# A change to a kernel

A Trainium2 kernel in raw Bass. Each change is traced through the code before it is run; then its result is given, and at the end why.

## The inputs

From the reference program:

~~~python
D_MODEL = 1024
BATCH = 1
SEQ = 512
DEPTH = 2
DEC_BATCH = 8
DEC_SEQ = 8
PAST_LEN = 1024
PAGE_SIZE = 128
HEAD_DIM = 64
SWA_WIDTH = D_MODEL // 2
N_Q_HEADS = SWA_WIDTH // HEAD_DIM
N_KV_HEADS = 2
Q_PER_KV = N_Q_HEADS // N_KV_HEADS
KV_WIDTH = N_KV_HEADS * HEAD_DIM
WINDOW = 128
ROPE_THETA = 500000.0
ROT_DIM = HEAD_DIM // 4
POOL_WINDOWS = (2, 4, 8, 16)
N_POOL_GROUPS = 4
POOL_WIDTH = D_MODEL // 4
POOL_GROUP = POOL_WIDTH // N_POOL_GROUPS
POOL_STATE = max(POOL_WINDOWS) - 1
N_MEM = 256
N_X_HEADS = 4
X_WIDTH = N_X_HEADS * HEAD_DIM
N_BRANCH = 3
IN_COLS = POOL_WIDTH + SWA_WIDTH + 2 * KV_WIDTH + X_WIDTH + N_BRANCH * D_MODEL
SPLITS = (POOL_WIDTH,
          POOL_WIDTH + SWA_WIDTH,
          POOL_WIDTH + SWA_WIDTH + KV_WIDTH,
          POOL_WIDTH + SWA_WIDTH + 2 * KV_WIDTH,
          POOL_WIDTH + SWA_WIDTH + 2 * KV_WIDTH + X_WIDTH)
D_FF = 256 * math.ceil(8 * D_MODEL / 3 / 256)
ALPHA = (2 * DEPTH) ** 0.25
BETA = (8 * DEPTH) ** -0.25
~~~

The reference program's inputs, by name, type and shape:

~~~text
x_prompt: float32 [1, 512, 1024]
x_sample: float32 [8, 8, 1024]
cache_swa_k: float32 [2, 8, 128, 2, 64]
cache_swa_v: float32 [2, 8, 128, 2, 64]
state_pool: float32 [2, 8, 15, 256]
cache_mem_k: float32 [2, 8, 256, 4, 64]
cache_mem_v: float32 [2, 8, 256, 4, 64]
mem_prompt: float32 [1, 256, 1024]
w_mem_k: float32 [2, 1024, 256]
w_mem_v: float32 [2, 1024, 256]
ffn1_w_gate: float32 [2, 1024, 2816]
ffn1_w_up: float32 [2, 1024, 2816]
ffn1_w_down: float32 [2, 2816, 1024]
ln1_g: float32 [2, 1024]
ln1_b: float32 [2, 1024]
w_in: float32 [2, 1024, 4352]
pool_mix: float32 [2, 4, 64, 64]
pool_scale: float32 [2, 256]
attn_sink: float32 [2, 8]
w_br_pool: float32 [2, 256, 1024]
w_br_swa: float32 [2, 512, 1024]
w_br_cross: float32 [2, 256, 1024]
w_o: float32 [2, 1024, 1024]
ln2_g: float32 [2, 1024]
ln2_b: float32 [2, 1024]
ffn2_w_gate: float32 [2, 1024, 2816]
ffn2_w_up: float32 [2, 1024, 2816]
ffn2_w_down: float32 [2, 2816, 1024]
ln3_g: float32 [2, 1024]
ln3_b: float32 [2, 1024]
~~~

## The kernel

This version passes the check below. Parts that the changes do not touch are left out, as marked.

~~~python
from contextlib import ExitStack
import concourse.bass as bass
from concourse import mybir
F32 = mybir.dt.float32
F32R = mybir.dt.float32r
ALU = mybir.AluOpType
ACT = mybir.ActivationFunctionType
AX = mybir.AxisListType
L = 2
P = 128
D = 1024
KC = D // P
KP = KC // 2
T_PROMPT = 512
DEC_B, DEC_T = 8, 8
T = T_PROMPT + DEC_B * DEC_T
TH = T // 2
D_FF = 2816
FC = D_FF // P
HD = 64
WIN = 128
# ... lines 22 to 31 left out
PAIR_MEM = 4
Q_IN = 0
Q_GATES = 5
Q_MERGE = 11
Q_WO = 21
PAIRS = 25
# ... lines 38 to 40 left out
PARTS = [(0, 1, 2), (3, 4, 5), (6, 7, 8)]
LAST = (9, 10)
SEQ = []
# ... lines 44 to 47 left out
FU = len(SEQ)
# ... lines 49 to 51 left out
EXTRA = 7
HEAD_SLOT = [(EXTRA, 4, 5, 6), (0, 2, 1, 3), (EXTRA, 4, 5, 6)]
TAIL_SLOT = [(EXTRA, 0, 2, 1, 3, 4, 5, 6), (4, EXTRA, 5, 6, 0, 2, 1, 3)]
# ... lines 55 to 80 left out
HEAD_QUARTER = (0, 2, 3, 1)
SUM = ("P5", "P6", "P7", "P3")
FORM = {"P1": 0, "P2": 1, "P3": 2, "P5": 3, "P7": 4, "P6": 5, "P4": 6}
H_FORM = {"P1": 0, "P5": 1, "P2": 2, "P6": 3, "P3": 4, "P7": 5, "P4": 6}
# ... lines 85 to 118 left out
def build(nc, wblk, wg, wd, wt_d, x0, mem0, cst_d, par_d, mks_d, mvs_d, kcs_d, vcs_d, sps_d,
          y_out, kT_out, v_out, poolp_out, pools_out, mk_out, mv_out, kc_out, vc_out):
    with ExitStack() as ctx:
        def sb(name, shape, dt=F32):
            return ctx.enter_context(nc.sbuf_tensor(name, [P] + shape, dt))
        def sem(name):
            return ctx.enter_context(nc.semaphore(name))
# ... lines 126 to 131 left out
        XT, WA, WB, HT, SCR = 4 * 7 * 4 * TH * 2, 24576, 28672, 3 * 7 * 4 * TH * 2, 14 * 4 * TH
# ... lines 133 to 136 left out
        o_xt, o_wa, o_wb, o_ht, o_scr = (sum(sizes[:i]) for i in range(5))
        def at(name, off, shape, dt=F32):
            return nc.alloc_sbuf_tensor_at(name, [P] + shape, dt, offset=base + off)
        xth, xtl = at("xth", o_xt, [KP, 7, TH], F32R), at("xtl", o_xt + XT // 2, [KP, 7, TH], F32R)
        xh, xl = at("xh", o_xt, [KC, T], F32R), at("xl", o_xt + KC * T * 4, [KC, T], F32R)
# ... lines 142 to 150 left out
        rawB = at("rawB", o_wb + 12288, [2048])
        fraw = [rawA, rawB]
        raw = rawA[:, :].rearrange("p (s n) -> p s n", s=2)
        wh = hiA[:, :].rearrange("p (s n) -> p s n", s=2)
        wl = loA[:, :].rearrange("p (s n) -> p s n", s=2)
        yh, yl = at("yh", o_wb, [KC, T], F32R), at("yl", o_wb + KC * T * 4, [KC, T], F32R)
        x_tail = [at("xh_tail", o_xt + 3 * TH * 4, [512], F32R), at("xl_tail", o_xt + XT // 2 + 3 * TH * 4, [512], F32R)]
        x_head = [[at(f"{n}_head{f}", o_ht + (0 if f else 16384) + 2048 * i, [512], F32R)
                   for i, n in enumerate(("wh", "wl"))] for f in range(2)]
        xbh, xbl = at("xbh", o_ht + HT - KP * TH * 4, [KP, TH], F32R), at("xbl", o_wb + 20480, [KP, TH], F32R)
        hth, htl = at("hth", o_ht, [3, 7, TH], F32R), at("htl", o_ht + HT // 2, [3, 7, TH], F32R)
        MB = o_ht + 8192
        assert o_wb + 2 * KC * T * 4 == MB
        mgh, mgl = at("mgh", MB, [KC * T], F32R), at("mgl", MB + KC * T * 4, [KC * T], F32R)
# ... lines 165 to 170 stand in the diff
        parts = {}
        for name, n in (("q", 4 * T), ("k", T), ("v", 5 * P), ("xq", 2 * T), ("xpp", 2 * XP_P),
                        ("prob0", 4 * 256), ("prob1", 4 * 256), ("pt", 2 * 512), ("qbd", DEC_B * 64),
                        ("xbd", 2 * DEC_B * 32)):
            parts[name] = at(name, off, [n])
            off += (n * 4 + 31) // 32 * 32
        assert off <= o_ht + HT
# ... lines 178 to 188 left out
        hf = at("hf", o_scr, [8, TH])
        u2, u3, c11, c12, c22 = (at(n, o_scr + (8 + i) * TH * 4, [TH])
# ... lines 191 to 193 left out
        lnsum = at("lnsum", o_scr + 12 * TH * 4, [T])
# ... lines 195 to 197 left out
        assert o_mem + 4 * N_MEM * 4 <= o_scr + SCR
        pair = [ctx.enter_context(nc.psum_tensor(f"pair{i}", [P, 2, 512], F32)) for i in range(2)]
        S = ctx.enter_context(nc.psum_tensor("S", [P, 2, 512], F32))
        TP = ctx.enter_context(nc.psum_tensor("TP", [P, 2, 512], F32))
        al = [pair[0][:, r, 0:TH] for r in range(2)]
        de = [pair[1][:, r, 0:TH] for r in range(2)]
        ep = S[:, 0, 0:TH]
        fa, fs3, fs1 = S[:, 1, :], TP[:, 0, :], TP[:, 1, :]
# ... lines 206 to 212 stand in the diff
            return ap.rearrange("p (h t) -> p h t", h=2)
# ... lines 214 to 219 stand in the diff
        stored, final_out = sem("stored"), sem("final_out")
        w_hi, w_lo = sem("w_hi"), sem("w_lo")
        f_hi, f_lo, f_lo_p = sem("f_hi"), sem("f_lo"), sem("f_lo_p")
        f_a21, f_sum = sem("f_a21"), sem("f_sum")
        blk_done, f_done = sem("blk_done"), sem("f_done")
        ep_set, p1_copied = sem("ep_set"), sem("p1_copied")
        al_act, al_dve, al_free = sem("al_act"), sem("al_dve"), sem("al_free")
        de_read, de_free, ep_free = sem("de_read"), sem("de_free"), sem("ep_free")
        c11_silu, c12_silu = sem("c11_silu"), sem("c12_silu")
        h_ready, h_hi, h_lo = sem("h_ready"), sem("h_hi"), sem("h_lo")
        xf_hi, xf_lo, xf_full = sem("xf_hi"), sem("xf_lo"), sem("xf_full")
        xt_sums, xt_hi, xt_lo = sem("xt_sums"), sem("xt_hi"), sem("xt_lo")
        head_silu, head_out, tail_add = sem("head_silu"), sem("head_out"), sem("tail_add")
        pair_free = [sem("pair_free0"), sem("pair_free1")]
        s_free, t_free = sem("s_free"), sem("t_free")
        x_hi = sem("x_hi")
        x_lo, x_lo_p = sem("x_lo"), sem("x_lo_p")
# ... lines 237 to 243 stand in the diff
        scores_done, max_ready, exp_done, prob_ready = sem("scores_done"), sem("max_ready"), sem("exp_done"), sem("prob_ready")
        tr_done, pv_done, y_hi = sem("tr_done"), sem("pv_done"), sem("y_hi")
        diff_ready, mix_done = sem("diff_ready"), sem("mix_done")
        merge_sum, merge_hi, merge_ready = sem("merge_sum"), sem("merge_hi"), sem("merge_ready")
        small_set = sem("small_set")
        block = ctx.enter_context(nc.Block())
        def pq(l, off):
            return l * PAIRS + (PAIR_MEM + off)
# ... lines 252 to 257 left out
        def done(fb, *what):
            return fb * len(RUN) + RUN_AT[what]
# ... lines 260 to 277 left out
        def tail_count(fb, w, h):
            return fb * KC + h * (KC // 2) + w + 1
# ... lines 280 to 311 left out
        def x_split(l, h, c):
            mine, s = (BY_POOL, x_lo_p) if c in BY_POOL else (BY_DVE, x_lo)
            return s, l * 2 * len(mine) + h * len(mine) + mine.index(c) + 1
        def x_full_count(l):
            return (l + 1) * 2 * len(BY_DVE)
        def xf_full_count(l, n, h, c):
            return (2 * l + n - 1) * 2 * KC + h * KC + c + 1
        def squares(c):
            return (hf[:, 1, :], hf[:, 3, :], hf[:, 5, :], hf[:, 6, :], u2[:, :], u3[:, :], c11[:, :], c22[:, :])[c]
        def square_sum_count(l, n, h, c):
# ... lines 322 to 327 stand in the diff
            if kind == "swa_sample":
                if t is S:
# ... lines 330 to 356 left out
            return WIN if group[0] == "swa" and group[1] == 0 else 0
        @block.sync
# ... lines 359 to 367 stand in the diff
            def swap_rows(l, i):
                sp.wait_ge(pair_free[i % 2], n_use(l, Q_IN + i // 2) + 2)
# ... lines 370 to 376 left out
            def load_unit(l, f, u):
                fb = l * 2 + f
                if 2 <= u < HEADS + 2:
                    sp.wait_ge(f_lo_p, lo_p_count(fb, "H", u - 2, 3))
                elif u >= 2:
                    sp.wait_ge(f_lo_p, lo_p_count(fb, u - 2, "P4"))
# ... lines 383 to 390 stand in the diff
                    src, n = wt_d[fb * 2 + u - FU], 4 * 512
                elif SEQ[u][0] == "G":
                    src, n = wg[fb * FC + SEQ[u][1]], 4 * P * KP
                else:
                    src, n = wd[(fb * len(PARTS) + SEQ[u][1]) * 4 + SEQ[u][2]], 4 * P * pairs_of(SEQ[u])
                sp.dma_start(fraw[u % 2][:, 0:n], src).then_inc(fraw_in[u % 2], 16)
            for s in range(2):
                sp.dma_start(mem[:, 4 * s:4 * s + 4, :], mem0[:, 4 * s:4 * s + 4, :]).then_inc(mem_in[s], 16)
                sp.dma_start(raw[:, s, :], wblk[s]).then_inc(raw_in[s], 16)
            load_pair(1)
            sp.dma_start(x[:, :, :], x0).then_inc(x_in, 16)
# ... lines 402 to 409 stand in the diff
            for l in range(L):
                sp.dma_start(mk_out[l], mtmp[:, l, 0:2 * N_MEM]).then_inc(mem_out, 16)
                sp.dma_start(mv_out[l], mtmp[:, l, 2 * N_MEM:]).then_inc(mem_out, 16)
            for l in range(L):
                for u in range(2, LOADS):
                    load_unit(l, 0, u)
                    if u == 6 and l > 0:
                        sp.wait_ge(xf_full, xf_full_count(l - 1, 2, 1, KC - 1))
                        sp.dma_start(par[:, :], par_d[l]).then_inc(par_in, 16)
                    if u == 8:
                        src = kcs_d[l].rearrange("p (b k) -> p b k", b=DEC_B)[:, :, DEC_T:WIN]
                        sp.dma_start(kc_out[l], src).then_inc(stored, 16)
                        sp.dma_start(vc_out[l], vcs_d[l, DEC_T:WIN, :]).then_inc(stored, 16)
                sp.wait_ge(f_done, done(2 * l, FU - 1, "P3"))
# ... lines 424 to 433 left out
                sp.wait_ge(blk_done, pq(l, 0) * 2 + 2)
# ... lines 435 to 450 left out
                sp.wait_ge(pair_free[0], n_use(l, Q_IN + 4) + 2)
                sp.wait_ge(pair_free[1], n_use(l, Q_IN + 4) + 2)
# ... lines 453 to 457 left out
                for i in range(10, PAIRS):
                    load_pair(pq(l, i))
                for u in range(LOADS):
                    load_unit(l, 1, u)
# ... lines 462 to 471 stand in the diff
            act.sem_inc(pair_free[0], 1)
            act.sem_inc(pair_free[1], 1)
# ... lines 474 to 485 stand in the diff
                if prod in QUARTER:
                    act.wait_ge(fraw_in[u % 2], load_count(fb, u))
                    src = quarter(u, prod, n)
                else:
                    which = {"P5": 0, "P7": 0, "P6": 1, "P3": 2}[prod]
                    act.wait_ge(f_sum, sum_count(fb, u, which))
                    src = sum_bank(prod, n)
                nc.scalar.activation(slot((hiA, hiB), prod, n), src, ACT.Copy).then_inc(f_hi, 1)
            def fill_head(fb, g, q):
                l, f = fb // 2, fb % 2
                s = HEAD_SLOT[g][q]
                if g == 2:
                    act.wait_ge(f_done, done(fb, "H", 0, q // 2, 1))
                elif fb == 0:
                    if s == EXTRA:
                        act.wait_ge(mem_ready, 2)
                    elif s < 4:
                        act.wait_ge(blk_done, 2 * PAIR_MEM)
                elif f == 1:
                    act.wait_ge(blk_done, 2 * pq(l, PAIRS) - 1 + s // 2 if s < 4 else 2 * pq(l, Q_WO))
                elif s == EXTRA:
                    act.wait_ge(f_done, done(fb - 1, SEQ.index(("D", 2, 3)), "P3"))
                else:
                    act.wait_ge(f_done, done(fb - 1, "T", TAIL_SLOT[1].index(s), 1))
                act.wait_ge(fraw_in[g % 2], load_count(fb, g))
                src = fraw[g % 2][:, HEAD_QUARTER[q] * 512:HEAD_QUARTER[q] * 512 + 512]
                nc.scalar.activation(head_slot(f, 0, g, q), src, ACT.Copy).then_inc(f_hi, 1)
# ... lines 513 to 669 left out
            def square(l, n, h):
                for c in range(KC):
                    act.wait_ge(cent, norm_count(l, n, h, c))
                    nc.scalar.activation(squares(c), x[:, c, half(h)], ACT.Square).then_inc(sq_ready, 1)
# ... lines 674 to 687 left out
            def finish_x(l, n, h, c):
                act.wait_ge(normed, norm_count(l, n, h, c))
                if 2 * l + n < 2 * L:
                    act.wait_ge(xf_lo, x_count(2 * l + n, h, c))
# ... lines 692 to 697 stand in the diff
                    root(l, 0, h)
                    for c in range(KC):
                        act.wait_ge(normed, norm_count(l, 0, h, c))
                        b = norm_bias(0, c)
                        last = nc.scalar.activation(xh[:, c, half(h)], x[:, c, half(h)], ACT.Identity, bias=b)
                        if c in BY_POOL:
# ... lines 704 to 713 stand in the diff
                fill_head(fb, 0, 0)
                square(l, n, 0)
# ... lines 716 to 734 left out
            for l in range(L):
# ... lines 736 to 762 left out
                def softmax_exp(i):
# ... lines 764 to 766 left out
                    src = score_view(S if kind in ("cross", "cross_sample") else prob[i % 2], kind)
                    dst = score_view(prob[i % 2], kind)
# ... lines 769 to 820 left out
                for n, (what, m) in enumerate(MERGE_STEPS):
                    qq = pq(l, Q_MERGE + n // 2)
                    act.wait_ge(blk_done, qq * 2 + n % 2 + 1)
# ... lines 824 to 829 left out
                    else:
                        round_w(qq + 1, n % 2)
                        act.wait_ge(merge_sum, l * KC + merge_order(m) + 1)
                        nc.scalar.activation(mgh[:, m * T:(m + 1) * T], tmp[:, merge_order(m) % 2, 0:T],
                                             ACT.Copy).then_inc(merge_hi, 1)
# ... lines 835 to 844 left out
        @block.vector
        def _(dve):
# ... lines 847 to 853 stand in the diff
                nc.vector.tensor_tensor(slot((loA, loB), prod, n), sum_bank(prod, n), slot((hiA, hiB), prod, n).bitcast(F32),
                                        ALU.subtract).then_inc(f_lo, 1)
            def first_sums(fb, u):
                n = pairs_of(SEQ[u]) * P
# ... lines 858 to 860 left out
                nc.vector.tensor_tensor(TP[:, :, 0:n], a21, a11_a22, ALU.subtract).then_inc(f_sum, 1)
            def second_sum(fb, u):
                n = pairs_of(SEQ[u]) * P
                nc.vector.tensor_tensor(fs1[:, 0:n], fraw[u % 2][:, 0:n], fs1[:, 0:n], ALU.subtract).then_inc(f_sum, 1)
            def third_sum(fb, u):
                n = pairs_of(SEQ[u]) * P
                nc.vector.tensor_tensor(fa[:, 0:n], fraw[u % 2][:, 2 * n:3 * n], fs1[:, 0:n], ALU.subtract).then_inc(f_sum, 1)
            def sums_of_x(fb, i):
# ... lines 869 to 872 left out
                else:
                    dve.wait_ge(xf_full, xf_full_count((fb - 1) // 2, (fb - 1) % 2 + 1, 1, 2 * i + 1))
# ... lines 875 to 959 left out
            def ffn(fb):
# ... lines 961 to 967 left out
                for u in range(HEADS, FU + 1):
# ... lines 969 to 997 left out
                    if d_old:
                        dve.wait_ge(f_done, done(fb, u - 1, "P4"))
                        onto_x(u - 1, 1, 0, al[r_old], True).then_inc(al_free, 1)
                        dve.wait_ge(f_done, done(fb, u - 1, "P3"))
# ... lines 1002 to 1010 left out
                    if d:
                        dve.wait_ge(f_done, done(fb, u, "P6"))
# ... lines 1013 to 1017 left out
                    elif u == HEADS:
                        rest_of_hidden(fb, 1, 0)
                    elif d_old and SEQ[u - 1][2] == 3:
                        rest_of_hidden(fb, SEQ[u - 2 - SEQ[u - 1][2]][1] // 2, 0)
                    if more:
                        rest_of_sum(fb, u + 1, "P5")
                        second_sum(fb, u + 1)
                    if d:
# ... lines 1026 to 1046 stand in the diff
                    nc.vector.tensor_tensor(x[:, c, half(h)], x[:, c, half(h)], TP[:, h, 0:TH], ALU.subtract).then_inc(cent, 1)
            def reciprocal(l, n, h):
                dve.wait_ge(std_ready, l * 6 + 2 * n + h + 1)
                nc.vector.reciprocal(S[:, h, 0:TH], S[:, h, 0:TH])
                dve.drain()
            def scale(n, h, c):
                g = par[:, P_LN + 16 * n + c:P_LN + 16 * n + c + 1]
                xc = x[:, c, half(h)]
                nc.vector.scalar_tensor_tensor(out=xc, in0=xc, scalar=g, in1=S[:, h, 0:TH],
                                               op0=ALU.mult, op1=ALU.mult).then_inc(normed, 1)
            def norm_plain(l):
                fb = 2 * l
                def rest_of_x(h, c):
                    if c in BY_DVE:
                        b = par[:, P_LN + 8 + c:P_LN + 9 + c]
                        dve.wait_ge(x_hi, x_hi_count(l, h, c))
                        nc.vector.scalar_tensor_tensor(out=xl[:, c, half(h)], in0=x[:, c, half(h)], scalar=b,
# ... lines 1064 to 1086 stand in the diff
                for c in range(KC):
                    scale(0, 1, c)
                    if c == KC - 1:
# ... lines 1090 to 1093 left out
            def norm_head(l, n):
                fb = 2 * l + n
                def residual(h):
# ... lines 1097 to 1104 left out
                    dve.drain().then_inc(sum_ready, 1)
                def rest_of_x(h, c):
                    dve.wait_ge(xf_hi, x_count(fb, h, c))
                    nc.vector.scalar_tensor_tensor(out=x_form((xtl, xbl), h, c), in0=x[:, c, half(h)],
                                                   scalar=par[:, P_LN + 16 * n + 8 + c:P_LN + 16 * n + 9 + c],
                                                   in1=x_form((xth, xbh), h, c).bitcast(F32), op0=ALU.add,
                                                   op1=ALU.subtract).then_inc(xf_lo, 1)
                if n == 1:
                    dve.wait_ge(half_done, l + 1)
# ... lines 1114 to 1134 stand in the diff
                center(l, n, 1)
                dve.drain().then_inc(t_free, 1)
                reciprocal(l, n, 1)
# ... lines 1138 to 1142 left out
                        rest_of_x(1, c - 1)
                    if c == 1:
                        head_hidden(fb, 0, 0)
# ... lines 1146 to 1158 stand in the diff
                for c in range(KC):
                    scale(2, 1, c)
                dve.drain().then_inc(s_free, 1)
            for l in range(L):
# ... lines 1163 to 1165 left out
                ffn(2 * l)
                dve.wait_ge(par_in, l * 16 + 16)
                norm_plain(l)
# ... lines 1169 to 1174 stand in the diff
                nc.vector.memset(qbd, 0.0)
                nc.vector.memset(xbd, 0.0)
                def rope(i):
                    dst = q[:, i, :] if i < 4 else k[:, :]
                    dve.drain()
                    dve.wait_ge(pair_free[i % 2], n_use(l, Q_IN + i // 2) + 2)
                    nc.vector.tensor_tensor(dst, tmp[:, i % 2, 0:T], cst[:, C_COS:C_COS + T], ALU.mult)
# ... lines 1182 to 1184 left out
                    nc.vector.tensor_tensor(dst, dst, prob[0][:, 0:T], ALU.add).then_inc(rope_done, 1)
# ... lines 1186 to 1198 left out
                for c in range(2):
                    dve.wait_ge(pair_free[c], n_use(l, Q_IN + 3) + 2)
# ... lines 1201 to 1205 left out
                def softmax_max(i):
# ... lines 1207 to 1225 left out
                    src = p4 if masked else s4
# ... lines 1227 to 1280 left out
                for n, (what, m) in enumerate(MERGE_STEPS):
                    qq = pq(l, Q_MERGE + n // 2)
                    rest_w(qq + 1, n % 2)
                    if what == 3:
                        o = merge_order(m)
                        acc = tmp[:, o % 2, 0:T]
# ... lines 1287 to 1295 left out
                        for (b, ps, freed), out in zip(sources, part):
                            at_gate = (m % 4 * 3 + b) * T
                            nc.vector.scalar_tensor_tensor(out=two(out), in0=two(gates[:, at_gate:at_gate + T]), scalar=1.0,
                                                           in1=halves(ps), op0=ALU.add, op1=ALU.mult).then_inc(freed, 1)
# ... lines 1300 to 1302 left out
                        nc.vector.tensor_tensor(acc, acc, part[2], ALU.add).then_inc(merge_sum, 1)
                        dve.wait_ge(merge_hi, l * KC + o + 1)
                        mt = slice(m * T, (m + 1) * T)
                        nc.vector.tensor_tensor(mgl[:, mt], acc, mgh[:, mt].bitcast(F32), ALU.subtract).then_inc(merge_ready, 1)
# ... lines 1307 to 1309 left out
                for i in range(3):
                    for s in range(2):
                        qq = pq(l, Q_WO) + i
                        rest_w(qq + 1, s)
                        dve.wait_ge(blk_done, qq * 2 + s + 1)
# ... lines 1315 to 1323 left out
        def _(pool):
            def add_squares(l, n, h):
# ... lines 1326 to 1335 stand in the diff
                for h in range(2):
                    for c in BY_DVE:
                        b = par[:, P_LN + 8 + c:P_LN + 8 + c + 1]
                        pool.wait_ge(*x_split(l, h, c))
                        nc.gpsimd.tensor_tensor(x[:, c, half(h)], x[:, c, half(h)], b.to_broadcast([P, TH]),
                                                ALU.add).then_inc(x_full, 1)
            def rest_of_quarter(fb, u, prod):
                n = pairs_of(SEQ[u]) * P
                pool.wait_ge(f_hi, filled(fb, u, prod))
                nc.gpsimd.tensor_tensor(slot((loA, loB), prod, n), quarter(u, prod, n),
                                        slot((hiA, hiB), prod, n).bitcast(F32), ALU.subtract).then_inc(f_lo_p, 1)
            def head(fb):
                for g in range(HEADS):
# ... lines 1349 to 1354 stand in the diff
                                                ALU.subtract).then_inc(f_lo_p, 1)
            def ffn(fb):
# ... lines 1357 to 1362 left out
                for p in range(KC):
# ... lines 1364 to 1366 left out
                    nc.gpsimd.tensor_tensor(tail_slot(f, 1, p), raw_p, tail_slot(f, 0, p).bitcast(F32),
                                            ALU.subtract).then_inc(f_lo_p, 1)
            def windows(c, t0, t1):
# ... lines 1370 to 1372 left out
                src = (xpp[:, c, :].unsqueeze(1), xps[:, c, :, :])
# ... lines 1374 to 1376 left out
                for step in range(2 if c == 0 else 4):
                    dst = bufs[step % 2]
# ... lines 1379 to 1384 left out
                    src = dst
# ... lines 1386 to 1388 left out
            for l in range(L):
# ... lines 1390 to 1394 left out
                for c in range(2):
                    pool.wait_ge(pair_free[c], n_use(l, Q_IN + 4) + 2)
# ... lines 1397 to 1406 left out
                    for h in range(2):
                        a = slice(h * 64, h * 64 + 64)
                        wp, _ = bufs[h]
# ... lines 1410 to 1412 left out
                    nc.gpsimd.tensor_tensor(dp, dp, xpp[:, c, POOL_STATE:XP_P], ALU.subtract)
                    nc.gpsimd.tensor_tensor(ds_, ds_, xps[:, c, :, POOL_STATE:XP_S], ALU.subtract)
                    pool.drain().then_inc(diff_ready, 1)
                head(2 * l + 1)
                ffn(2 * l + 1)
# ... lines 1418 to 1425 stand in the diff
                for h in halves:
                    nc.tensor.matmul(out(h), wt[0], xt[0](h), start=(kk == 0), stop=False)
                for h in halves:
                    nc.tensor.matmul(out(h), wt[0], xt[1](h), start=False, stop=False)
                for h in halves:
                    last = nc.tensor.matmul(out(h), wt[1], xt[0](h), start=False, stop=(kk == nk - 1))
                return last
            def wt(s, c, parts=(wh, wl)):
                return [t[:, s, c * P:(c + 1) * P] for t in parts]
            def two_halves(ap):
                return ap.rearrange("p (s f) -> p s f", s=2)
            def xs(t, c):
                return lambda h: t[:, c, h * TH:(h + 1) * TH]
            def begin(qq, s, u=None):
                pe.wait_ge(w_lo, qq * 2 + s + 1)
                if u is not None:
                    pe.wait_ge(pair_free[s], u + 1)
            def project(l, qq, s, u, halfway=None):
# ... lines 1444 to 1448 left out
                last.then_inc(blk_done, 1)
            def project_first(l, qq, u):
                lag = KC // 2
                for h in range(2):
                    turns = [(c, 0) for c in range(lag)] + [(c - lag * s, s) for c in range(lag, KC) for s in range(2)]
                    for c, s in turns + [(c, 1) for c in range(KC - lag, KC)]:
                        if h == 0 and c == 0:
                            begin(qq, s, u)
# ... lines 1457 to 1463 stand in the diff
                            mean(l, 0, 1)
                        if (h, c, s) == (0, KC - 1, 1):
                            variance(l, 0, 1)
            for l in range(L):
                for s in range(2):
# ... lines 1469 to 1473 left out
                    last.then_inc(blk_done, 1)
                for s in range(2):
                    begin(l * 2 + 1, s, l * 2 + 1)
                for j in range(2):
                    js = slice(j * P, (j + 1) * P)
                    for c in range(KC):
                        both = [lambda h, w=w: w[:, :, c * P:(c + 1) * P] for w in split_of(2 * l + 1)]
                        last = mm3(lambda h: two_halves(pair[j][:, 0, 0:2 * P]), (memh[:, c, js], meml[:, c, js]),
# ... lines 1482 to 1491 stand in the diff
                    nc.tensor.matmul(TP[:, h, 0:TH], ones, lnsum[:, half(1)], start=False, stop=True).then_inc(mean_done, 1)
            def variance(l, n, h):
                if h == 0:
                    pe.wait_ge(s_free, s_count(l, f"var{n}") + 1)
                for c in SQUARE_SUMS:
                    pe.wait_ge(sq_sum, square_sum_count(l, n, h, c))
                    nc.tensor.matmul(S[:, h, 0:TH], ones, squares(c), start=(c == 0), stop=False)
# ... lines 1499 to 1502 left out
            def finish_halves(l, n, qq, parts):
                for h in range(2):
                    for s, (p, tiles, moving, k0, nk, u) in enumerate(parts):
# ... lines 1506 to 1513 left out
                        if h == 1:
                            last.then_inc(blk_done, 1)
                        elif s == 1:
                            last.then_inc(half_done, 1)
            def product(fb, u, prod):
# ... lines 1519 to 1524 left out
                read, count = (al_act, 2 * g_count(fb, u)) if unit[0] == "G" else (al_dve, 2 * d_count(fb, u))
# ... lines 1526 to 1540 left out
                for i in range(n):
# ... lines 1542 to 1546 left out
                    else:
                        q_no, form = PARTS[unit[1]][i], H_FORM[prod]
# ... lines 1549 to 1560 left out
            def head(fb):
                f = fb % 2
                l, n = ((fb - 1) // 2, 2 - f) if fb else (None, None)
                for _, g, w, h in [what for what in RUN if what[0] == "H"]:
# ... lines 1565 to 1572 left out
                    for c in range(KC):
                        q_no = 2 * w + c % 2
# ... lines 1575 to 1586 left out
            def tail(fb):
                l, n = fb // 2, 2 * (fb % 2)
                for h in range(2):
                    for p in range(KC):
# ... lines 1591 to 1597 left out
                        for i in range(4):
                            j = 2 * LAST[0] + i
                            place, q_no = h_place(j, h), j // 2
# ... lines 1601 to 1622 left out
            for l in range(L):
                ffn(2 * l)
                def scores(i):
# ... lines 1626 to 1628 left out
                    if g[0] == "swa":
                        _, n, kv = g
# ... lines 1631 to 1679 left out
                def values(i):
# ... lines 1681 to 1683 left out
                    if g[0] == "swa":
                        _, n, kv = g
# ... lines 1686 to 1750 left out
                for n, (what, m) in enumerate(MERGE_STEPS):
                    s = n % 2
                    qq, u = pq(l, Q_MERGE + n // 2), n_use(l, Q_MERGE + n // 2)
# ... lines 1754 to 1793 left out
def pack_weights(a, np):
# ... lines 1795 to 1799 left out
    for l in range(L):
# ... lines 1801 to 1806 left out
        for what, m in MERGE_STEPS:
            src, c0 = (br, 0) if what == 3 else (gate, what * D)
# ... lines 1809 to 1812 left out
def pack_units(a, np):
# ... lines 1814 to 1818 left out
    wg, wd, wt = [], [], []
# ... lines 1820 to 1858 left out
def kernel(**inputs):
# ... lines 1860 to 1865 left out
    xs = a["x_sample"].reshape(DEC_B * DEC_T, D)
# ... lines 1867 to 1881 left out
    sp = a["state_pool"].reshape(L, DEC_B, POOL_STATE, 2, P)
    wg, wd, wt = pack_units(a, np)
# ... lines 1884 to 1926 left out
~~~

## The check

Each version is built for the chip and then run in the instruction-level simulator with its race detector on. The run must end, and the outputs must be finite and agree with the reference within bounds. A version can fail by a data race, a semaphore race, a deadlock, NaN or inf, wrong values, a read of memory that it has not written, or a refusal by the build. The simulator fills memory that was never written with NaN and refuses most reads of bytes that still belong to an earlier tile.

## Change 1, to the kernel above

~~~diff
--- before.py
+++ after.py
@@ -165,6 +165,9 @@
         memh, meml = at("memh", o_ht, [KC, N_MEM], F32R), at("meml", o_ht + 8192, [KC, N_MEM], F32R)
         mwh = at("mwh", o_scr, [2, 1024], F32R)
         mwl = at("mwl", o_ht + 32768, [2, 1024], F32R)
+        raw_mem = rawB[:, :].rearrange("p (s n) -> p s n", s=2)
+        qwh, qwl = at("qwh", o_ht + 16000, [2, 1024], F32R), at("qwl", o_ht + 40192, [2, 1024], F32R)
+        assert 11 * TH * 4 <= 16000 and 16000 + 8192 <= HT // 2 and HT // 2 + 11 * TH * 4 <= 40192 and 40192 + 8192 <= HT
         mem = at("mem", o_ht + 16384, [KC, N_MEM])
         mtmp = at("mtmp", o_ht + 24576, [L, 4 * N_MEM])
         off = MB
@@ -206,7 +209,13 @@
         ident = cst[:, C_ID:C_ID + P]
         ones = cst[:, C_ONES:C_ONES + P]
         def split_of(qq):
+            if (qq - PAIR_MEM) % PAIRS == Q_IN and qq >= PAIR_MEM:
+                return qwh, qwl
             return (mwh, mwl) if qq < PAIR_MEM and qq % 2 else (wh, wl)
+        def raw_of(qq):
+            if qq < PAIR_MEM and qq % 2:
+                return raw_mem, raw_mem_in, (qq // 2 + 1) * 16
+            return raw, raw_in, (qq // 2 + 1 if qq < PAIR_MEM else qq - 1) * 16
         def halves(t):
             return t[:, :, 0:TH]
         def two(ap):
@@ -214,6 +223,7 @@
         cst_in, x_in, par_in = sem("cst_in"), sem("x_in"), sem("par_in")
         mem_in = [sem("mem_in0"), sem("mem_in1")]
         raw_in = [sem("raw_in0"), sem("raw_in1")]
+        raw_mem_in = [sem("raw_mem_in0"), sem("raw_mem_in1")]
         fraw_in = [sem("fraw_in0"), sem("fraw_in1")]
         mem_out, memkv_in = sem("mem_out"), sem("memkv_in")
         caches_in, values_in, state_in = sem("caches_in"), sem("values_in"), sem("state_in")
@@ -237,7 +247,7 @@
         x_full = sem("x_full")
         mem_hi, mem_ready = sem("mem_hi"), sem("mem_ready")
         half_done = sem("half_done")
-        sum_ready, mean_done, cent = sem("sum_ready"), sem("mean_done"), sem("cent")
+        sum_ready, chunk_sum, mean_done, cent = sem("sum_ready"), sem("chunk_sum"), sem("mean_done"), sem("cent")
         sq_ready, sq_sum, sq_used, std_ready, normed = sem("sq_ready"), sem("sq_sum"), sem("sq_used"), sem("std_ready"), sem("normed")
         rot_clear, rot_in, rope_done, v_done = sem("rot_clear"), [sem("rot_in0"), sem("rot_in1")], sem("rope_done"), sem("v_done")
         qbd_ready, xbd_ready = sem("qbd_ready"), sem("xbd_ready")
@@ -322,6 +332,12 @@
             return (l * 6 + 2 * n + h) * len(SQUARE_SUMS) + SQUARE_SUMS.index(c) + 1
         def half(h):
             return slice(h * TH, (h + 1) * TH)
+        def sum_ready_count(l, n, h):
+            return l * 4 + ((0, 0), (1, 0), (1, 1), (2, 0)).index((n, h)) + 1
+        def chunk_sum_place(w):
+            return (lnsum[:, half(0)], lnsum[:, half(1)], c12[:, :])[w]
+        def chunk_sum_count(fb, w):
+            return fb * 3 + w + 1
         def merge_order(m):
             return MERGED.index(m)
         def score_view(t, kind):
@@ -359,9 +375,12 @@
         def _(sp):
             def load_block(qq, s):
                 b = qq * 2 + s
-                if b >= 2:
+                dst, arrived, _ = raw_of(qq)
+                if 2 <= qq < PAIR_MEM:
+                    sp.wait_ge(w_lo, b - 3)
+                elif qq >= PAIR_MEM:
                     sp.wait_ge(w_lo, b - 1)
-                sp.dma_start(raw[:, s, :], wblk[b]).then_inc(raw_in[s], 16)
+                sp.dma_start(dst[:, s, :], wblk[b]).then_inc(arrived[s], 16)
             def load_pair(qq):
                 for s in range(2):
                     load_block(qq, s)
@@ -383,8 +402,10 @@
                     sp.wait_ge(f_sum, sum_count(fb, u - 2, 2))
                 elif f == 0 and l > 0:
                     sp.wait_ge(f_lo_p, lo_p_count(fb - 1, "T", 4 * u + 3))
+                elif fb == 0:
+                    sp.wait_ge(w_lo, 2 * (PAIR_MEM - 1 + u))
                 elif u == 0:
-                    sp.wait_ge(w_lo, 2 * (pq(l, PAIRS) if f else PAIR_MEM))
+                    sp.wait_ge(w_lo, 2 * pq(l, PAIRS))
                 elif f == 1:
                     sp.wait_ge(blk_done, 2 * pq(l, Q_WO))
                 if u >= FU:
@@ -402,8 +423,8 @@
             load_pair(2)
             sp.dma_start(cst[:, :], cst_d).then_inc(cst_in, 16)
             load_pair(3)
+            load_unit(0, 0, 0)
             load_unit(0, 0, 1)
-            load_unit(0, 0, 0)
             sp.dma_start(par[:, :], par_d[0]).then_inc(par_in, 16)
             sp.wait_ge(pair_free[1], PAIR_MEM + 1)
             sp.wait_ge(pair_free[0], PAIR_MEM + 1)
@@ -462,10 +483,10 @@
                 if l + 1 < L:
                     load_unit(l + 1, 0, 0)
                     load_unit(l + 1, 0, 1)
-            for h in range(2):
-                sp.wait_ge(xf_full, xf_full_count(L - 1, 2, h, KC - 1))
-                sp.dma_start(y_out[:, :, half(h)], x[:, :, half(h)]).then_inc(final_out, 16)
-            sp.wait_ge(final_out, 32)
+            for h, first, last in ((0, 0, KC), (1, 0, 4), (1, 4, KC)):
+                sp.wait_ge(xf_full, xf_full_count(L - 1, 2, h, last - 1))
+                sp.dma_start(y_out[:, first:last, half(h)], x[:, first:last, half(h)]).then_inc(final_out, 16)
+            sp.wait_ge(final_out, 48)
             sp.wait_ge(stored, (2 + 7) * L * 16)
         @block.scalar
         def _(act):
@@ -474,12 +495,13 @@
             act.sem_inc(s_free, 1)
             act.sem_inc(t_free, 1)
             def round_w(qq, s):
-                act.wait_ge(raw_in[s], (qq + 1) * 16)
+                src, arrived, count = raw_of(qq)
+                act.wait_ge(arrived[s], count)
                 if qq > 1 and qq <= PAIR_MEM:
                     act.wait_ge(blk_done, qq * 2 + s - 3)
                 elif qq > PAIR_MEM:
                     act.wait_ge(blk_done, qq * 2 + s - 1)
-                nc.scalar.activation(split_of(qq)[0][:, s, :], raw[:, s, :], ACT.Copy).then_inc(w_hi, 1)
+                nc.scalar.activation(split_of(qq)[0][:, s, :], src[:, s, :], ACT.Copy).then_inc(w_hi, 1)
             def fill(fb, u, prod):
                 n = pairs_of(SEQ[u]) * P
                 act.wait_ge(f_done, done(fb, *((u - 1, prod) if u > HEADS else head_of_slot(SLOT[prod]))))
@@ -692,6 +714,9 @@
                 nc.scalar.activation(x[:, c, half(h)], x[:, c, half(h)], ACT.Identity,
                                      bias=norm_bias(n, c)).then_inc(xf_full, 1)
             def norm_plain(l):
+                act.wait_ge(f_done, done(2 * l, SEQ.index(("D", 2, 3)), "P3"))
+                for s in range(2):
+                    round_w(pq(l, Q_IN), s)
                 prime(ACT.Sqrt)
                 for h in range(2):
                     square(l, 0, h)
@@ -704,10 +729,6 @@
                             act.drain()
                             last = nc.scalar.activation(x[:, c, half(h)], x[:, c, half(h)], ACT.Identity, bias=b)
                         last.then_inc(x_hi, 1)
-                        if h == 0 and c in (1, 3):
-                            s = c // 2
-                            act.wait_ge(f_done, done(2 * l, "T", max(map(TAIL_SLOT[0].index, (2 * s, 2 * s + 1))), 1))
-                            round_w(pq(l, Q_IN), s)
             def norm_head(l, n):
                 fb = 2 * l + n
                 prime(ACT.Sqrt)
@@ -847,7 +868,7 @@
             def rest_w(qq, s):
                 dve.wait_ge(w_hi, qq * 2 + s + 1)
                 hi, lo = (t[:, s, :] for t in split_of(qq))
-                nc.vector.tensor_tensor(lo, raw[:, s, :], hi.bitcast(F32), ALU.subtract).then_inc(w_lo, 1)
+                nc.vector.tensor_tensor(lo, raw_of(qq)[0][:, s, :], hi.bitcast(F32), ALU.subtract).then_inc(w_lo, 1)
             def rest_of_sum(fb, u, prod):
                 n = pairs_of(SEQ[u]) * P
                 dve.wait_ge(f_hi, filled(fb, u, prod))
@@ -1026,21 +1047,21 @@
                         dve.wait_ge(f_done, done(fb, u, "P2"))
                         onto_x(u, 0, 0, ep, True).then_inc(ep_free, 1)
                 for w in range(KC // 2):
-                    tail_sums(fb, w, 0)
+                    tail_onto_x(fb, w, 0)
+                    if w > 0:
+                        tail_into_mean(w)
+                    if fb % 2 == 0 and w < 2:
+                        rest_w(pq(fb // 2, Q_IN), w)
             def tail_onto_x(fb, w, h):
                 dve.wait_ge(f_done, done(fb, "T", 2 * w + 1, h))
                 xw = x[:, 2 * w:2 * w + 2, half(h)]
                 nc.vector.tensor_tensor(xw, xw, halves(pair[w % 2]), ALU.add).then_inc(tail_add, 1)
-            def tail_into_mean(w, h):
+            def tail_into_mean(w):
                 dve.drain()
                 acc = two(lnsum[:, :])
-                nc.vector.tensor_tensor(acc, x[:, 0:2, half(h)] if w == 1 else acc, x[:, 2 * w:2 * w + 2, half(h)], ALU.add)
+                nc.vector.tensor_tensor(acc, x[:, 0:2, half(0)] if w == 1 else acc, x[:, 2 * w:2 * w + 2, half(0)], ALU.add)
                 if w == KC // 2 - 1:
                     dve.drain().then_inc(sum_ready, 1)
-            def tail_sums(fb, w, h):
-                tail_onto_x(fb, w, h)
-                if w > 0:
-                    tail_into_mean(w, h)
             def center(l, n, h):
                 dve.wait_ge(mean_done, l * 6 + (2 * n + h + 1))
                 for c in range(KC):
@@ -1064,23 +1085,15 @@
                                                        in1=xh[:, c, half(h)].bitcast(F32), op0=ALU.add,
                                                        op1=ALU.subtract).then_inc(x_lo, 1)
                 center(l, 0, 0)
-                tail_sums(fb, 0, 1)
+                tail_onto_x(fb, 0, 1)
                 reciprocal(l, 0, 0)
                 for c in range(KC):
                     scale(0, 0, c)
                     if c > 0:
                         rest_of_x(0, c - 1)
-                    if c == 1:
-                        tail_sums(fb, 1, 1)
-                    if c == 3:
-                        rest_w(pq(l, Q_IN), 0)
-                        tail_onto_x(fb, 2, 1)
-                    if c == 5:
-                        tail_onto_x(fb, 3, 1)
-                        rest_w(pq(l, Q_IN), 1)
+                    if c in (1, 3, 5):
+                        tail_onto_x(fb, (c + 1) // 2, 1)
                 rest_of_x(0, KC - 1)
-                tail_into_mean(2, 1)
-                tail_into_mean(3, 1)
                 center(l, 0, 1)
                 dve.drain().then_inc(t_free, 1)
                 reciprocal(l, 0, 1)
@@ -1114,21 +1127,17 @@
                     residual(0)
                 center(l, n, 0)
                 if n == 2:
-                    tail_sums(fb - 1, 0, 1)
+                    tail_onto_x(fb - 1, 0, 1)
                 reciprocal(l, n, 0)
                 for c in range(KC):
                     scale(n, 0, c)
                     if c > 0:
                         rest_of_x(0, c - 1)
-                    if n == 2 and c == 1:
-                        tail_sums(fb - 1, 1, 1)
-                    if n == 2 and c == 4:
-                        tail_onto_x(fb - 1, 2, 1)
+                    if n == 2 and c in (1, 4):
+                        tail_onto_x(fb - 1, 1 + c // 4, 1)
                 rest_of_x(0, KC - 1)
                 if n == 2:
                     tail_onto_x(fb - 1, 3, 1)
-                    tail_into_mean(2, 1)
-                    tail_into_mean(3, 1)
                 else:
                     dve.wait_ge(blk_done, 2 * pq(l, PAIRS))
                     residual(1)
@@ -1146,13 +1155,13 @@
                 rest_of_x(1, KC - 1)
             def norm_last(l):
                 center(l, 2, 0)
-                tail_sums(2 * l + 1, 0, 1)
+                tail_onto_x(2 * l + 1, 0, 1)
                 reciprocal(l, 2, 0)
                 for c in range(KC):
                     scale(2, 0, c)
                     if c in (1, 5):
-                        tail_sums(2 * l + 1, 1 + c // 4, 1)
-                tail_sums(2 * l + 1, 3, 1)
+                        tail_onto_x(2 * l + 1, 1 + c // 4, 1)
+                tail_onto_x(2 * l + 1, 3, 1)
                 center(l, 2, 1)
                 dve.drain().then_inc(t_free, 1)
                 reciprocal(l, 2, 1)
@@ -1169,6 +1178,7 @@
                 nc.vector.tensor_scalar(par[:, P_SCALE:P_SCALE + 2], par[:, P_SCALE:P_SCALE + 2], 0.5, None, ALU.mult)
                 nc.vector.tensor_scalar(small[:, 32:41], par[:, P_SINK:P_SINK + 9], -1.0, None, ALU.mult)
                 nc.vector.memset(xpp[:, :, 0:POOL_STATE], 0.0)
+                dve.wait_ge(blk_done, 2 * pq(l, Q_IN) + 2)
                 for t in swapped:
                     last = nc.vector.memset(t, 0.0)
                 last.then_inc(rot_clear, 1)
@@ -1326,10 +1336,18 @@
                 for c in SQUARE_SUMS:
                     pool.wait_ge(sq_ready, norm_count(l, n, h, c + 1))
                     nc.gpsimd.tensor_tensor(squares(c), squares(c), squares(c + 1), ALU.add).then_inc(sq_sum, 1)
+            def add_chunks(fb, w):
+                if w == 0:
+                    pool.wait_ge(mean_done, fb // 2 * 6 + 4 * (fb % 2) + 1)
+                pool.wait_ge(tail_add, tail_count(fb, w, 1))
+                nc.gpsimd.tensor_tensor(chunk_sum_place(w), x[:, 2 * w, half(1)], x[:, 2 * w + 1, half(1)],
+                                        ALU.add).then_inc(chunk_sum, 1)
             def finish_norm(l):
                 for h in range(2):
                     add_squares(l, 0, h)
                     for c in BY_POOL:
+                        if h == 0 and c < 6:
+                            add_chunks(2 * l, c // 2)
                         pool.wait_ge(x_hi, x_hi_count(l, h, c))
                         nc.gpsimd.tensor_tensor(xl[:, c, half(h)], x[:, c, half(h)], xh[:, c, half(h)].bitcast(F32),
                                                 ALU.subtract).then_inc(x_lo_p, 1)
@@ -1349,6 +1367,8 @@
                     for q_no in range(4):
                         if fb and (g, q_no) in ((0, 1), (1, 2)):
                             add_squares((fb - 1) // 2, (fb - 1) % 2 + 1, g)
+                        if fb and fb % 2 == 0 and (g, q_no) in ((0, 1), (0, 3), (1, 0)):
+                            add_chunks(fb - 1, ((0, 1), (0, 3), (1, 0)).index((g, q_no)))
                         pool.wait_ge(f_hi, filled(fb, "H", g, q_no))
                         raw_q = fraw[g % 2][:, HEAD_QUARTER[q_no] * 512:HEAD_QUARTER[q_no] * 512 + 512]
                         nc.gpsimd.tensor_tensor(head_slot(fb % 2, 1, g, q_no), raw_q, head_slot(fb % 2, 0, g, q_no).bitcast(F32),
@@ -1418,8 +1438,10 @@
                 if l + 1 < L:
                     head(2 * l + 2)
                 else:
-                    for h in range(2):
-                        add_squares(l, 2, h)
+                    add_squares(l, 2, 0)
+                    for w in range(3):
+                        add_chunks(2 * l + 1, w)
+                    add_squares(l, 2, 1)
         @block.tensor
         def _(pe):
             def mm3(out, wt, xt, kk, nk, halves=(0, 1)):
@@ -1457,7 +1479,7 @@
                             pe.wait_ge(tail_add, tail_count(2 * l, 2 + s, 1))
                         if s == 0:
                             pe.wait_ge(*x_split(l, h, c))
-                        last = mm3(lambda h: pair[s][:, h, 0:TH], wt(s, c), (xs(xh, c), xs(xl, c)), c, KC, (h,))
+                        last = mm3(lambda h: pair[s][:, h, 0:TH], wt(s, c, split_of(qq)), (xs(xh, c), xs(xl, c)), c, KC, (h,))
                         if h == 1 and c == KC - 1:
                             last.then_inc(blk_done, 1)
                         if (h, c, s) == (0, 2, 1):
@@ -1482,10 +1504,20 @@
                                    both, c, KC, (0,))
                 last.then_inc(blk_done, 2)
             def mean(l, n, h):
-                pe.wait_ge(sum_ready, l * 6 + (2 * n + h + 1))
+                if n == 1 or h == 0:
+                    pe.wait_ge(sum_ready, sum_ready_count(l, n, h))
                 if h == 0:
                     pe.wait_ge(t_free, t_count(l, f"mean{n}") + 1)
-                if n == 1:
+                if n != 1 and h == 1:
+                    fb = 2 * l + n // 2
+                    for w in range(3):
+                        pe.wait_ge(chunk_sum, chunk_sum_count(fb, w))
+                        nc.tensor.matmul(TP[:, 1, 0:TH], ones, chunk_sum_place(w), start=w == 0, stop=False)
+                    pe.wait_ge(tail_add, tail_count(fb, 3, 1))
+                    for c in (KC - 2, KC - 1):
+                        last = nc.tensor.matmul(TP[:, 1, 0:TH], ones, x[:, c, half(1)], start=False, stop=c == KC - 1)
+                    last.then_inc(mean_done, 1)
+                elif n == 1:
                     nc.tensor.matmul(TP[:, h, 0:TH], ones, lnsum[:, half(h)], start=True, stop=True).then_inc(mean_done, 1)
                 else:
                     nc.tensor.matmul(TP[:, h, 0:TH], ones, lnsum[:, half(0)], start=True, stop=False)
~~~

### Trace

1. Hunks in order.
 - Allocations: `raw_mem` (a view of `rawB`), `qwh` at o_ht+16000, `qwl` at o_ht+40192.
 - `split_of` and `raw_of`: Q_IN splits go to `qwh, qwl`; odd memory pairs go through `raw_mem`.
 - Semaphores `raw_mem_in`, `chunk_sum`; counts `sum_ready_count`, `chunk_sum_count`; places lnsum half 0, lnsum half 1, `c12`.
 - SP: new `w_lo` thresholds, swapped first unit loads, y_out in three pieces.
 - ACT: `round_w` through `raw_of`; both Q_IN rounds at the head of `norm_plain`, the `"T"` waits gone.
 - DVE: `rest_w` for Q_IN inside `ffn`; half-1 sums removed; a `blk_done` wait before the `swapped` memsets.
 - Pool: `add_chunks` at three sites.
 - PE: `project_first` reads `split_of(qq)`; `mean` for half 1 with n != 1 takes three chunk sums and two x chunks.

2. Bytes. TH=288 and HT=48384, so HT//2=24192. The asserts give 12672<=16000, 24192<=24192, 36864<=40192 and 48384<=48384, so all hold. `rawB` covers o_wb+12288..20480 and `xbl` starts at 20480, so they do not meet.

3. Raw counts. `raw_in[s]` gets pairs 0, 2, 4, 5 and on. Pair 0 waits 16, pair 2 waits 32, pair 4 waits (4-1)*16=48, the third increment. `raw_mem_in` gets pairs 1 and 3: 16 and 32. For l=1, pair 29 waits 28*16, and it is load number 28. These agree.

4. Is a raw half overwritten early? Pair 2 has b=4,5 and waits `w_lo` 1,2: blocks 0,1 are consumed. Pair 3 has b=6,7 and waits 3,4: blocks 2,3. Unit 0 into rawA waits 2*3=6, past block 5; unit 1 into rawB waits 8, past block 7. Pair 4 waits 7,8. The swapped order follows the rising thresholds.

5. `qwh` overlays hth from place 13 (16000/1152=13.9) up; `qwl` does the same in htl. ACT first waits `done(2 * l, SEQ.index(("D", 2, 3)), "P3")`, the product DVE also takes last for a down unit. Tail hiddens must lie in places 0..10, which the assert states; `h_place` is left out. `xbh` (43776 on) overlaps `qwl`, but it is an input form of the FFN's earlier products.

6. Attention overlays: q is 8192..17408, k to 19712, v to 22272, xq to 26880, xpp to 31104, prob0 to 35200, prob1 to 39296, pt to 43392, qbd to 45440, xbd to 47488. The memsets of qbd and xbd would hit `qwl` while PE reads it. They follow `dve.wait_ge(blk_done, 2 * pq(l, Q_IN) + 2)`, which needs both Q_IN blocks finished. The xpp memset before it lies in 26880..31104, clear of both. `rope` also follows the wait. Could that wait hang? Everything DVE owes PE for the first projection is issued in `norm_plain`, earlier. It closes.

7. Removed `"T"` wait in ACT. It also guarded something else: `x_tail[0]` is o_xt+3456..5504, and xh chunk 2 half 0 is 4608..5760. Can ACT write it while PE reads T slot 0 for half 1? ACT waits `normed` for c=2; DVE issues `scale(0, 0, c)` after `tail_onto_x(fb, 0, 1)`, which waits for T 1 of half 1. The Trainium skill's TensorE page says matmuls complete in program order, so T 0 is done too. `x_tail[1]` (35712 on) meets xl chunk 7 half 1, written later still.

8. Can `rest_w` in `ffn` hang? After the first tail add DVE waits `w_hi` for block 2*pq. ACT needs D 2 3 P3, the raw load and old `blk_done` values (5+s for l=0; 57+s for l=1). The eight tail slots are distinct, so tail fills wait on no T product. The load of Q_IN is in left-out lines; no printed line makes it depend on a T product. No cycle appears.

9. `sum_ready`. DVE now gives one per FFN tail and two residuals: 4 per layer, in order (0,0),(1,0),(1,1),(2,0). `sum_ready_count` is l*4+1..4. Correct.

10. `add_chunks` w=0 overwrites lnsum half 0, which PE reads in mean h=0. The wait is `mean_done` fb//2*6+4*(fb%2)+1: fb=0 gives 1, fb=1 gives 5, fb=2 gives 7. These are mean(l,0,0) and mean(l,2,0). w=1 and w=2 follow on the same queue.

11. If `c22` has index 4 in its list, it lies at 12*TH*4, on lnsum half 0, and is `squares(7)`. At each site `add_squares` of half 0 is issued on Pool before chunk 0. ACT's half-1 squares wait `cent`, after `mean_done`, after PE read the sums. `c12` is not in `squares`; whether a head silu uses it early is left out.

12. Coverage: chunks 0..5 come through three sums, 6 and 7 directly from x, start at w=0, stop at c=7, in bank TP 1. DVE's `center` of half 0 reads TP 0, another bank. `finish_norm` needs BY_POOL to give c//2=0,1,2 for c<6; BY_POOL is left out. `tail_add` for w=2 comes from DVE c=3 in `norm_plain`, c=4 in `norm_head` and c=5 in `norm_last`, none needing Pool's chunk. PE reads x half 1 before `center` alters it, since that waits `mean_done`.

13. Drains removed from DVE: `center(…,1)` reads x through `mean_done`, which follows `tail_add`; `reciprocal` keeps its drain. The remaining `tail_into_mean` keeps `dve.drain()` ahead of its reads.

14. Output: half 0 waits chunk 7; half 1 waits chunk 3, then 7. Three DMAs give 48, as awaited. `split_of` matches pairs 4 and 29 only; 54 is never loaded.

15. No fault follows from the printed lines. The riskiest access is the `qwl` overlay against qbd and xbd, closed by the new `blk_done` wait; next is xh over `x_tail`, closed by `normed`. Remaining doubt sits in `c12`, BY_POOL and SP's left-out loads. The forecast is a pass.

Verdict before the run: it passes the check (chance of passing: 77 in 100).

### Result

The version failed with a data race.

~~~text
RaceCondition: Single-core race (core 0)
WRITE(lnsum_102) without proper synchronization with prior op READ(c22_100) which is PE instruction #2960, but this WRITE is only synchronized with PE instructions through #2955.
Prior Instruction I-17259 :  PE Matmult wait:S[sq_ready]>=8 out=[dt.float32@S_set:[[1024, 128], [1, 288]]] in=[dt.float32@c22_100_set:[[288, 128], [1, 288]], dt.float32@cst_set+1280:[[2082, 128], [1, 128]]] start_tensor_calc=False stop_tensor_calc=True tile_size=(128, 128) tile_position=(0, 0)  update:S[sq_used]++1
Current Instruction I-12741 :  PL TensorTensor wait:S[tail_add]>=5 out=[dt.float32@lnsum_102_set:[[576, 128], [1, 288]]] in=[dt.float32@x_set+288:[[4608, 128], [1, 288]], dt.float32@x_set+864:[[4608, 128], [1, 288]]] op=AluOpType.add  update:S[chunk_sum]++1
~~~

## Trying a fix

Pool writes `lnsum` while PE instruction #2960 reads `c22`; Pool is ordered only after PE #2955. The write waits `tail_add` 5, which is `tail_count(0, 0, 1)`: `add_chunks(0, 0)` into lnsum half 0. `c22`, `squares(7)`, shares those bytes; likely it is fifth from `u2`, at 12*TH*4 as `lnsum` is. The read waits `sq_ready` 8, so it ends `variance(0, 0, 0)`. The new wait on `mean_done` covers only the earlier mean; Pool's own half-0 sums do not cover PE's read of `c22`. Step 11 missed that reader. The write must follow the variance. `reciprocal` shows `std_ready` reaching `l * 6 + 2 * n + h + 1`, the same threshold for half 0, after the root of that variance. One line serves all three call sites.

~~~diff
--- before.py
+++ after.py
@@ -1339,5 +1339,5 @@
             def add_chunks(fb, w):
                 if w == 0:
-                    pool.wait_ge(mean_done, fb // 2 * 6 + 4 * (fb % 2) + 1)
+                    pool.wait_ge(std_ready, fb // 2 * 6 + 4 * (fb % 2) + 1)
                 pool.wait_ge(tail_add, tail_count(fb, w, 1))
                 nc.gpsimd.tensor_tensor(chunk_sum_place(w), x[:, 2 * w, half(1)], x[:, 2 * w + 1, half(1)],
~~~

The root needs the finished variance, which itself follows the mean, so `std_ready` orders the write after both PE reads of these bytes. The thresholds 1, 5, 7 and 11 match `reciprocal`. At every site Pool has already issued the half-0 square sums that the root needs, so no cycle appears. The remaining risk lies in left-out lines: the producer order inside the root, early writers of `c12`, and a second fault hidden by this one. Chance of passing: 83 in 100.

The patched version passed the check.

The run confirms that the reported race is gone and no other fault appeared; the patched version was not run on a chip. The patch cures the fault, giving up any overlap of the first sum with the variance and its root. A place for the sum that no square uses would not need this order. What the root waits for is a guess at left-out lines. `sq_used` might release Pool earlier.

## Why change 1 failed

The rule is that a write must be ordered after every earlier read and write of its bytes, under any name. In the kernel before the change, DVE order gave this: `tail_into_mean(1, 1)`, the first half-1 write of `lnsum`, came after `reciprocal(l, 0, 0)`. A chip would be exposed too: the Trainium skill's architecture page says engines run in parallel and calls unsynced access a real hazard. The wrong value was not run.

The trace in hindsight. Step 11 found the alias, "on lnsum half 0, and is `squares(7)`", then asked only about Pool's own `add_squares` and ACT's half-1 squares. It assumed without checking that PE had finished with half 0's squares.

The printed loop of `variance` reads `squares(c)` for `SQUARE_SUMS`; the read of `squares(7)` is in left-out lines and is known from the message. The loop was still reason to ask when PE is done with half 0's squares. Step 10 had correctly counted the guard as 1, 5 and 7 for the first three FFNs (the fourth gives 11), all of them mean events, which precede the variance. Step 7 had already placed `tail_onto_x(fb, 0, 1)` in DVE's order. Setting it beside the following `reciprocal(l, 0, 0)` shows that its `tail_add` can arrive before any proof that PE has read `c22`.

Step 11 also left out ACT's half-0 write of `squares(7)`. It waits `cent`, and neither wait in the failing `add_chunks` covers its completion. A second race there is likely, though no run showed it; the wait in the patched version orders that write too.

Step 15 put the remaining doubt partly on `c12`, which the patched version keeps, and named the `qwl` overlay as riskiest. The buffer arithmetic of steps 5 to 7 recounts correctly. Step 6 has a slip that does not change its conclusion: `rest_w` for Q_IN, whose `w_lo` PE awaits in `begin`, is issued in `ffn` and not in `norm_plain`, which is earlier still.

To carry over. When a write into an aliased scratch buffer moves to another engine, list every earlier reader and writer of every name on those bytes and find the wait the old engine's program order supplied, here `std_ready`. A wait on one reader (the mean) does not cover a later one (the variance).
